# A change to a kernel

A Trainium2 kernel in raw Bass. Each change is traced through the code before it is run; then its result is given, and at the end why.

## The inputs

From the reference program:

~~~python
D_MODEL = 2048
BATCH = 1
SEQ = 256
DEPTH = 1
HEAD_DIM = 128
N_HEADS_A = 8
N_HEADS_B = 8
D_A = N_HEADS_A * HEAD_DIM
D_B = N_HEADS_B * HEAD_DIM
D_MIX = D_A + D_B
IDX_HEADS = 16
IDX_DIM = 64
DSA_TOPK_MAX = 256
MOBA_BLOCK = 256
MOBA_TOPK_MAX = 3
DSA_Q_CHUNK = 64
MOBA_Q_CHUNK = 16
RMS_EPS = 1e-6
NEG_INF = -1e30
COL_WIDTHS = [D_A, D_A, D_A, D_A,
              IDX_HEADS * IDX_DIM, IDX_DIM, IDX_HEADS,
              D_B, D_B, D_B, D_B]
D_IN = sum(COL_WIDTHS)
COL_SPLITS = [int(s) for s in np.cumsum(COL_WIDTHS)[:-1]]
D_MIX_2 = D_MODEL
RWKV_HEAD = 64
RWKV_WIDTH = D_MIX_2 // 2
RWKV_HEADS = RWKV_WIDTH // RWKV_HEAD
DECAY_LORA = 64
AAA_LORA = 64
GATE_LORA = 160
GN_EPS = 64e-5
QK_NOPE = 128
QK_ROPE = 64
V_HEAD = 128
MLA_WIDTH = D_MIX_2 - RWKV_WIDTH
MLA_HEADS = MLA_WIDTH // V_HEAD
Q_LORA = 512
KV_LORA = 512
ROPE_THETA = 10000.0
Q_BLOCK = 128
D_FF = 5632
CONV_W = 3
NORM_EPS = 1e-6
NEG_INF_2 = -1e30
D_IN_2 = sum(IN_SPLITS)
def setup_inputs(seed=0):
    out = dict(first_inputs(seed))
    for name, value in second_inputs(seed + 1).items():
        if name != "x":
            out[name + "_2"] = value
    return out
def setup_inputs(seed=0):
    import zlib
    import numpy as np
    out = dict(_drawn_inputs(seed))
    spreads = {}
    factors = {'b_ada': 5.589,
     'g_norm': 4.218,
     'q_norm_a': 8.0,
     'k_norm_a': 8.0,
     'k_norm_idx': 5.782,
     'q_norm_b': 8.0,
     'k_norm_b': 8.0,
     'rwkv_w2_2': 64.0,
     'rwkv_k_k_2': 27.481,
     'rwkv_gn_w_2': 16.184,
     'rwkv_gn_b_2': 45.61,
     'mla_q_norm_g_2': 8.0,
     'mla_kv_norm_g_2': 5.574,
     'ffn_conv_b_2': 27.61,
     'rwkv_k_a_2': 5.085,
     'rwkv_r_k_2': 3.729,
     'ffn_norm_g_2': 7.636}
    for name, (base, spread) in spreads.items():
        noise = np.random.default_rng([zlib.crc32(name.encode()), seed]).standard_normal(out[name].shape)
        drawn = base * np.exp(spread * noise) if base else spread * noise
        out[name] = jnp.asarray(drawn.astype(out[name].dtype))
    for name, factor in factors.items():
        out[name] = (out[name] * factor).astype(out[name].dtype)
    return out
~~~

## The kernel

This version passes the check below. Parts that the changes do not touch are left out, as marked.

~~~python
from contextlib import ExitStack
from itertools import islice
import numpy as np
import concourse.bass as bass
from concourse import mybir
F32 = mybir.dt.float32
F32R = mybir.dt.float32r
I32 = mybir.dt.int32
ALU = mybir.AluOpType
ACT = mybir.ActivationFunctionType
AX_X = mybir.AxisListType.X
ds = bass.ds
P = 128
L = 256
TT = L // P
D = 2048
# ... lines 17 to 19 left out
D_A = HEADS * DH
# ... lines 21 to 34 left out
N = 64
C = 64
NCH = L // C
# ... lines 38 to 47 left out
VEC = {}
# ... lines 49 to 59 left out
        row = 0
# ... lines 61 to 65 left out
class Chain:
    def __init__(self, eng, sem):
        self.eng, self.sem, self.n, self.i, self.per = eng, sem, 0, None, 0
    def value(self):
        return self.n if self.i is None else self.i * self.per + self.n
    def mark(self, ins):
        ins.then_inc(self.sem, 1)
        self.n += 1
        return ins
    def wait(self):
        self.eng.wait_ge(self.sem, self.value())
# ... lines 77 to 80 left out
        self.i, self.per, self.start = i, per, self.n
# ... lines 82 to 84 left out
class Steps:
    def __init__(self, sem, names):
        self.sem, self.names, self.at = sem, names, 0
    def mark(self, ins, name):
        assert self.names[self.at % len(self.names)] == name, (self.names[self.at % len(self.names)], name)
        self.at += 1
        ins.then_inc(self.sem, 1)
    def again(self, times, names):
        self.at += times * names
    def wait_turn(self, eng, name, step, i, per):
        eng.wait_ge(self.sem, i * per + (step * len(self.names) + (self.names.index(name) + 1)))
    def wait(self, eng, name, step):
        eng.wait_ge(self.sem, step * len(self.names) + (self.names.index(name) + 1))
def build(nc, a, out):
    ctx = ExitStack()
    with ctx:
# ... lines 101 to 104 left out
        BANK = [ctx.enter_context(nc.psum_tensor(f"bank{i}", [P, 512], F32)) for i in range(8)]
# ... lines 106 to 109 left out
        X = sb("X", 0, TT, D)
# ... lines 111 to 115 left out
        YR = sb("YR", 20480, 8, L)
# ... lines 117 to 129 left out
        def at(off, *shape):
            n = int(np.prod(shape))
            assert off + n <= ARENA, (off, n)
            v = arena[:, off:off + n]
            used[0] = off + n
            if len(shape) == 1:
                return v
            names = "abcd"[:len(shape)]
            return v.rearrange(f"p ({' '.join(names)}) -> p {' '.join(names)}",
                               **{m: s for m, s in zip(names[1:], shape[1:])})
        def col(name, j=0, n=1):
            g, row, _ = VEC[name]
# ... lines 142 to 160 left out
        Z1 = at(4096, 2, TT, D_A)
        QT = at(8192, 2, HEADS, L)
        KTT = at(12288, 2, HEADS, L)
# ... lines 164 to 198 left out
        RK = at(7168, 8, L)
        PT2 = at(24224, 2, SPAN)
        CQ = at(9472, 4, LORA)
        YM = at(9472, TT, 1024)
        KPE = at(11520, TT, ROPE)
        CT = at(11648, 8, L)
        QN = at(13696, HEADS, L)
        KN = at(15744, HEADS, L)
# ... lines 207 to 233 left out
        chunk_start = at(25252, L)
        YMT = at(7168, 8, L)
        heads4 = lambda v: v.rearrange("p (q n) -> p q n", q=4)
        heads4x2 = lambda v: v.rearrange("p (q two n) -> p q two n", q=4, two=2)
        LBr, AKr = ([[heads4x2(half1[:, 2048 * par + o + 512 * s_:2048 * par + o + 512 * (s_ + 1)]) for s_ in range(2)]
                     for par in range(2)] for o in (0, 1024))
        BKt = [[half1[:, 4096 + 512 * s_:4096 + 512 * (s_ + 1)] for s_ in range(2)], [at(21504 + 512 * s_, 512) for s_ in range(2)]]
# ... lines 241 to 247 stand in the diff
        low_block, fold_tmp = masks[:, 768:896].rearrange("p (two n) -> p two n", two=2), masks[:, 896:960]
        upto_diag, below = low_block[:, 0, :], low_block[:, 1, :]
        level0 = masks[:, 960:1024]
        I2 = masks[:, 1024:1088]
        head_ones = masks[:, 1088:1216]
        head_cols = head_ones.rearrange("p (h m) -> p h m", h=2)[:, :, 0]
        end_s = small[:, 264:296].rearrange("p (f c) -> p f c", c=NCH)
        mid_s = small[:, 296:328].rearrange("p (f c) -> p f c", c=NCH)
        fac = small[:, 328:360].rearrange("p (f c) -> p f c", c=NCH)
# ... lines 257 to 329 left out
        pe_step, act_step, dve_step = sem("pe_step"), sem("act_step"), sem("dve_step")
        pe_state, act_state, dve_state = sem("pe_state"), sem("act_state"), sem("dve_state")
        pe_new_state, act_tokens = sem("pe_new_state"), sem("act_tokens")
# ... lines 333 to 371 left out
        def attention_act(act, heads, base, S_sb, Pr, PTs, beside=lambda h: None):
# ... lines 373 to 380 left out
            def turn(h):
# ... lines 382 to 384 left out
                act.activation(PTs[:, h % 2, :], BANK[2 + h % 2][:, 0:SPAN], ACT.Copy).then_inc(probsT_taken, 1)
# ... lines 386 to 420 left out
        def load_params(eng, names):
            for name, _ in names:
# ... lines 423 to 496 left out
        def lows_before(n):
            split = [m for m in range(n) if not whole(m)]
            both = sum(shared(m) for m in split)
            return 2 * len(split) - both, both
        def low_part(eng, n, s, more, ready, fine=False):
            w = (s, width_of(n), tiles_of(n))
            eng.wait_ge(hi_ready, more * 2 + (2 * nth(n) + s + 1))
            lo, raw, hi = (half(*v, *w) for v in (low_of(n), raw_of(n), high_of(n)))
            for k in ((slice(0, 1), slice(1, 2)) if fine else (slice(0, 2),)):
                last = eng.tensor_tensor(lo[:, k, :], raw[:, k, :], hi[:, k, :], ALU.subtract)
            last.then_inc(ready, 1)
# ... lines 508 to 524 stand in the diff
        dve_state_names = both("Sum") + both("S")
        def view(tensor, at_slot, width, k=PK):
            return tensor[:, at_slot, :].rearrange("p (k n) -> p k n", k=k)[:, :, 0:width]
        def half(tensor, at_slot, s, width, k):
            return view(tensor, at_slot, width, k)[:, s * k // 2:(s + 1) * k // 2, :]
        @block.sync
        def _(sp):
            def load(n, src, width, k=PK, shift=0):
# ... lines 533 to 571 left out
            sp.dma_start(kin_g, a["k_norm_idx"][0:1, :].to_broadcast([P, IDX_DIM])).then_inc(params_in, 16)
# ... lines 573 to 580 left out
            with sp.Fori(2, 8) as j:
                chunk(n_br, w_in, j * CH, CH, shift=j * PIECES)
            with sp.Fori(0, 8) as j:
# ... lines 584 to 586 left out
            with sp.Fori(0, 4) as i:
# ... lines 588 to 592 left out
            with sp.Fori(0, 6) as i:
# ... lines 594 to 604 left out
            for m, (c, q) in enumerate(WO2_ORDER):
                if m == 1:
                    sp.wait_ge(probsT_ready, 3 * HEADS)
                elif m == 3:
# ... lines 609 to 611 left out
            with sp.Fori(0, FF // CH) as i:
# ... lines 613 to 621 left out
            with sp.Fori(1, FT // PK - 1) as i:
# ... lines 623 to 626 left out
            for n, (t, s) in enumerate(((0, 0), (0, 1), (1, 1))):
                sp.wait_ge(fin_ready, n + 1)
                o = slice(s * D // 2, (s + 1) * D // 2)
# ... lines 630 to 632 left out
        def _(pool):
# ... lines 634 to 655 left out
            def lows(first, end):
                with pool.Fori(0, (end - first) // PIECES) as i:
# ... lines 658 to 668 left out
            own.link(pool.memset(I2, 0.0))
            own.link(pool.memset(head_ones, 0.0))
            own.link(pool.affine_select(out=I2, in_=I2, compare_op=ALU.not_equal, fill=1.0, base=0,
                                        pattern=[[-1, N]], channel_multiplier=1))
            own.link(pool.affine_select(out=I2, in_=I2, compare_op=ALU.not_equal, fill=1.0, base=-N,
                                        pattern=[[-1, N]], channel_multiplier=1))
            for h in range(2):
                own.link(pool.memset(head_ones[h * N:(h + 1) * N, h * N:(h + 1) * N], 1.0))
            own.link(pool.memset(chunk_start, 1.0))
            pool.memset(chunk_start.rearrange("p (c t) -> p c t", t=C)[:, :, 0], 0.0).then_inc(rw_masks, 1)
            R_, K_, V_ = RKV[:, 0:8], RKV[:, 8:16], RKV[:, 16:24]
# ... lines 680 to 694 left out
            for f in range(8):
                ins = pool.tensor_scalar(RK[:, f, :], RK[:, f, :], col("rwkv_r_k_2", f), None, ALU.mult)
            ins.then_inc(rk_ready, 1)
# ... lines 698 to 700 left out
            def fold(dst, src):
                own.link(pool.tensor_tensor(dst, src[:, 0:N], src[:, N:2 * N], ALU.add))
            def half_blocks(dst, compare):
                own.link(pool.affine_select(out=block_tmp, in_=head_ones, compare_op=compare, fill=0.0, base=0,
                                            pattern=[[1, P]], channel_multiplier=-1))
                fold(dst, block_tmp)
            half_blocks(below, ALU.is_gt)
            half_blocks(upto_diag, ALU.is_ge)
            def level_mask(dst, b, odd):
# ... lines 710 to 714 left out
                                            pattern=[[-2 * b, nb], [0, b]], channel_multiplier=1))
                own.link(pool.affine_select(out=v, in_=v, compare_op=ALU.is_ge, fill=0.0, base=at_row + b - 1,
                                            pattern=[[2 * b, nb], [0, b]], channel_multiplier=-1))
                fold(dst, block_tmp)
            level_mask(level0, 1, 0)
            for m in range(LEVELS):
                level_mask(level[m], 1 << m, 1)
            pool.memset(small[:, 508:509], 0.0).then_inc(scan_masks, 1)
# ... lines 723 to 733 stand in the diff
                    D_.wait(pool, f"LB_{s}", c)
                    below_level(1, s, c)
                    if c >= 2:
                        S_.wait(pool, f"U_{s}", c - 2)
                    z = Zi[c % 2][s]
                    L_.mark(pool.tensor_tensor(z, LBr[c % 2][s][:, :, 1, :], level[0].unsqueeze(1).to_broadcast([P, 4, N]),
                                               ALU.mult), f"Zm_{s}")
                    L_.wait(pool, f"Zm_{s}", c)
                    L_.mark(pool.tensor_tensor(z, z, I2.unsqueeze(1).to_broadcast([P, 4, N]), ALU.add), f"Z0_{s}")
                for m in range(2, LEVELS):
# ... lines 744 to 746 left out
            for g in range(4):
                v = head_sel.rearrange("p (h m) -> p h m", h=2)
                own.link(pool.affine_select(out=v, in_=v, compare_op=ALU.not_equal, fill=1.0, base=-32 * g,
                                            pattern=[[-16, 2], [0, N]], channel_multiplier=1))
            pool.memset(small[:, 509:510], 0.0).then_inc(sel_set, 1)
            for g in range(4):
                k = slice(8 + 2 * g, 10 + 2 * g)
# ... lines 754 to 765 left out
        def _(pe):
            def highs(n, s, more=0):
                pe.wait_ge(hi_ready, more * 2 + (2 * nth(n) + s + 1))
            def split(n, k, more=0, pk=PK):
# ... lines 770 to 772 left out
                elif k % (pk // 2) == 0:
                    pe.wait_ge(lo_ready, more * (1 if shared(n) else 2) + (by_pool + k // (pk // 2) + 1))
            def done(k, last, pk=PK):
                if k == pk // 2 - 1:
                    last.then_inc(half_done, 1)
                elif k == pk - 1:
# ... lines 779 to 785 left out
            def high_product(out, hx, kk, t, w, start):
                o = slice(t * P, (t + 1) * P)
# ... lines 788 to 811 left out
            def feat_chunk(n, pair, width, more=0, begin=lambda kk: None, pk=PK):
                for q in range(KT // pk):
                    wh, wl = view(WH, nth(n + q) % 2, width, pk), view(WL, (n + q) % NSLOT, width, pk)
                    for k in range(pk):
# ... lines 816 to 818 left out
                        for f in range(width // P):
                            o = slice(f * P, (f + 1) * P)
# ... lines 821 to 845 left out
            def ada_piece(n, k, bank):
                arrived(n)
                for g in range(4):
                    o = slice(32 * g, 32 * g + 32)
                    last = pe.matmul(bank[o, :], CW[:, k, :], WR[:, n % NSLOT, g * CH:(g + 1) * CH], start=k == 0,
# ... lines 851 to 915 left out
            def to_feature(src, g, first, base, scaled=False):
                bank = BANK[first + (base + g) % 2]
# ... lines 918 to 1205 left out
            def sums_and_gates(h):
                if 2 <= h < 6:
                    bonus_sum(h - 2)
                elif h >= 6:
# ... lines 1210 to 1219 left out
            P_ = Steps(pe_step, pe_names)
            A_, D_, L_ = Steps(act_step, act_names), Steps(dve_step, dve_names), Steps(pool_step, pool_names)
            S_, AS_, DS_ = Steps(pe_state, pe_state_names), Steps(act_state, act_state_names), Steps(dve_state, dve_state_names)
            N_, B_ = Steps(pe_new_state, both("S")), Steps(act_tokens, both("BK"))
            halves = (slice(0, N), slice(N, P))
            swapped = halves[::-1]
            chunk_of = lambda v, c: v[:, :, c * C:(c + 1) * C]
            def each(s, bank, c0, width, *terms, swap=False, qs=range(4)):
                o = BANK[4 * s + bank][:, c0:c0 + 4 * width].rearrange("p (q n) -> p q n", q=4)
                for q in qs:
                    for n, (x, y) in enumerate(terms):
                        for h, to in zip(halves, swapped if swap else halves):
                            yield pe.matmul(o[to, q, :], x(h, q), y(h, q), start=(n == 0), stop=(n == len(terms) - 1))
            def four(*where, **how):
                for last in each(*where, **how):
                    pass
                return last
            def in_turn(one, other, ratio=1):
                other_last = None
                for last in one:
                    for other_last in islice(other, ratio):
                        pass
                for other_last in other:
                    pass
                return last, other_last
# ... lines 1245 to 1248 left out
            def of_pair(v):
                return lambda h, q: v[h, q, :]
            unit = lambda h, q: I2[h, :]
            def state_part(name, s, c, qs=range(4)):
                par = c % 2
                ak = lambda i: (lambda h, q: AKr[par][s][h, q, i, :])
                lb = lambda i: (lambda h, q: LBr[par][s][h, q, i, :])
                tok = lambda i: (lambda h, q: BKt[par][s][h, (4 * i + q) * N:(4 * i + q + 1) * N])
                r_, a_ = of_set(chunk_of(RA[:, 0], c), s), of_set(chunk_of(KKn, c), s)
                state, u, v = of_pair(ST[par][s]), of_pair(Us[s]), of_pair(Vp[par][s])
                if name == "P1":
                    return each(s, 2, 0, N, *([(a_, state)] if c else []), (ak(1), v), swap=True, qs=qs)
                if name == "U":
                    return each(s, 2, 4 * N, N, (of_pair(Zi[par][s]), of_pair(P1[s])), swap=True, qs=qs)
# ... lines 1263 to 1268 stand in the diff
                    if c >= 1:
                        DS_.wait(pe, f"S_{s}", c - 1)
                        AS_.wait(pe, f"Y_{s}", c - 1)
                    else:
# ... lines 1273 to 1279 stand in the diff
                    B_.wait(pe, f"BK_{s}", c + 1)
# ... lines 1281 to 1295 stand in the diff
                a_, b_, k_, v_ = (chunk_of(v, c) for v in (KKn, Bv, RKV[:, 8:16], RKV[:, 16:24]))
                for s in range(2):
                    lb = each(s, 0, 0, 2 * C, (of_set(b_, s), of_set_ra(c, s)))
                    if c == 0:
                        for last in lb:
                            pass
                    else:
                        state_wait("P1", s, c - 1)
                        last, p1_last = in_turn(lb, state_part("P1", s, c - 1), ratio=1 if c == 1 else 2)
                    P_.mark(last, f"LB_{s}")
                    if c >= 1:
# ... lines 1307 to 1313 stand in the diff
                    if c == 0:
                        for last in ak:
                            pass
                    else:
                        state_wait("U", s, c - 1)
                        last, u_last = in_turn(ak, state_part("U", s, c - 1))
                    P_.mark(last, f"AK_{s}")
                    if c >= 1:
                        S_.mark(u_last, f"U_{s}")
# ... lines 1323 to 1331 stand in the diff
                        for last in state_part("S", s, c - 1):
                            pass
                        N_.mark(last, f"S_{s}")
# ... lines 1335 to 1380 stand in the diff
                    for last in state_part(name, s, NCH - 1):
                        pass
                    S_.mark(last, f"{name}_{s}")
            for s in range(2):
                AS_.wait(pe, f"Y_{s}", NCH - 1)
            pe.wait_ge(g_copied, 4)
            for g in range(4):
# ... lines 1388 to 1394 left out
            def y_spread():
                pe.wait_ge(y_rstd_sq, 1)
                pe.wait_ge(sel_set, 1)
                for g in range(4):
                    o = slice(32 * g, 32 * g + 32)
# ... lines 1400 to 1454 left out
            with pe.Fori(1, FF // CH) as i:
                gate_up(i)
            def down(g, first, final, more=0):
                pe.wait_ge(a_ready, more + (g + 1))
                for c in range(4):
# ... lines 1460 to 1463 left out
                    for s in range(2):
                        ks = range(s * PK // 2, (s + 1) * PK // 2)
                        highs(n, s, more * PIECES)
                        for k in ks:
                            for t in range(TT):
                                o = slice(t * P, (t + 1) * P)
# ... lines 1470 to 1480 left out
            with pe.Fori(0, 4) as i:
# ... lines 1482 to 1485 left out
            for t in range(TT):
                o = slice(t * P, (t + 1) * P)
# ... lines 1488 to 1497 left out
        def _(act):
            own = Chain(act, act_chain_s)
            act.dma_start(c_rows[0:KT, :], a["c"][0].rearrange("(a n) -> a n", n=P)).then_inc(c_in, 16)
            for t in range(TT):
                act.dma_start(X[:, t, :], a["x"][0, t * P:(t + 1) * P, :]).then_inc(x_in, 16)
            def high(n, more=0, first=lambda s: None):
                for s in range(2):
# ... lines 1505 to 1515 left out
                    act.activation(half(WH, nth(n) % 2, *w), half(WR, n % NSLOT, *w), ACT.Copy).then_inc(hi_ready, 1)
# ... lines 1517 to 1521 left out
            def read_chunk(n, pair, dsts, func=ACT.Copy, more=0, width=CH, parts=P):
                act.wait_ge(piece_done, more + (n + PIECES))
                for t, dst in enumerate(dsts):
                    act.activation(dst, BANK[2 * pair + t][0:parts, 0:width], func).then_inc(act_took, 1)
# ... lines 1526 to 1530 left out
            for t in range(TT):
                act.activation(XN[t], X[:, t, :], ACT.Square, accum_out=ss[:, t:t + 1]).then_inc(ssq_ready, 1)
# ... lines 1533 to 1535 left out
            act.activation(XN[1], X[:, 1, :], ACT.Copy, scale=rstd[:, 1:2]).then_inc(xn_ready, 1)
            def take_in(g):
                act.wait_ge(xT_ready, g + 1)
                act.activation(xT[:, 2 * g:2 * g + 2, :].rearrange("p f n -> p (f n)"), BANK[TURN_BANK[g]][:, :],
                               ACT.Copy).then_inc(xT_taken, 2)
# ... lines 1541 to 1554 left out
            def take_split(hf, groups, base, ht, n, gains=None, biases=None):
                for g in range(groups):
# ... lines 1557 to 1561 left out
                    for f in range(2):
                        k = 2 * g + f
                        src = BANK[4 + (base + g) % 2][:, f * L:(f + 1) * L]
                        if biases:
                            ins = act.activation(hf[:, g % 2, f, :], src, ACT.Identity, bias=biases[k], scale=gains[k])
                        else:
                            ins = act.activation(hf[:, g % 2, f, :], src, ACT.Copy, scale=gains[k] if gains else 1.0)
                        ins.then_inc(xT_taken, 1)
                high(n + 3)
            for e in range(8):
# ... lines 1572 to 1575 left out
                act.activation(mod_row, BANK[0][:, :], ACT.Copy).then_inc(row_took, 1)
# ... lines 1577 to 1580 left out
                if e == 7:
                    act.wait_ge(piece_done, key_at(3) + 1)
                    act.activation(KIT, BANK[1][:, 0:L], ACT.Copy).then_inc(kiT_taken, 1)
# ... lines 1584 to 1589 left out
            def take_stage(i):
                act.wait_ge(half_done, nth(pair_at(7, i)) + 1)
                for t in range(TT):
                    act.activation(stage[:, i, t, :], BANK[2 + t][:, :], ACT.Copy).then_inc(act_took, 1)
            def take_queries(j):
                act.wait_ge(piece_done, pair_at(7, j) + 1)
                for t in range(TT):
                    act.activation(QI[:, 4 * j + 2 * t:4 * j + 2 * t + 2, :].rearrange("p a n -> p (a n)"),
                                   BANK[4 + 2 * j + t][:, :], ACT.Copy).then_inc(act_took, 1)
# ... lines 1599 to 1602 left out
            def take_heads(b, c):
                act.wait_ge(headT_ready, b * 4 + c + 1)
                dst = QT if c < 2 else KTT
# ... lines 1606 to 1611 left out
            for t in range(TT):
                act.activation(KI[:, t, :], BANK[0][:, t * P:t * P + KW], ACT.Copy).then_inc(act_took, 1)
# ... lines 1614 to 1623 left out
            act.activation(KB.rearrange("p a n -> p (a n)"), BANK[4][:, :], ACT.Copy).then_inc(kb_ready, 1)
# ... lines 1625 to 1661 left out
            act.dma_start(gate_row, a["b_ada"][0:1, 2 * D:3 * D].to_broadcast([P, D])).then_inc(bgate_in, 16)
            def take_y(g):
                act.wait_ge(xT_ready, 8 + g + 1)
                act.activation(HH[:, 2 * g:2 * g + 2, :].rearrange("p k n -> p (k n)"), y_bank(g)[:, :],
                               ACT.Copy).then_inc(xT_taken, 2)
            def gate_then_high(h):
                if h in Y_TURNS:
                    take_y(Y_TURNS.index(h))
                if h == 2 * HEADS - 1:
                    act.wait_ge(piece_done, n_gate + KT)
                    act.activation(gate_sum, BANK[0][:, :], ACT.Copy).then_inc(row_took, 1)
# ... lines 1673 to 1681 left out
            def squares(c, junk, base):
                for t in range(TT):
                    act.wait_ge(x_updated, base + 2 * c + t + 1)
                    act.activation(junk[:, t, c * CH:(c + 1) * CH], X[:, t, c * CH:(c + 1) * CH], ACT.Square,
# ... lines 1686 to 1711 left out
            for j in range(3):
                rest_then_next(n_c + PIECES * j)
                act.wait_ge(piece_done, n_c + PIECES * (j + 1))
                for t in range(TT):
                    for (b0, b1), which, (c0, c1) in C_PARTS[j]:
                        dst = KPE[:, t, :] if which == 2 else CQ[:, 2 * which + t, c0:c1]
                        ins = act.activation(dst, BANK[2 * (2, 1, 2)[j] + t][:, b0:b1], ACT.Copy, scale=rstd[:, t:t + 1])
                    ins.then_inc(act_took, 1)
# ... lines 1720 to 1734 left out
            def low_rank_out(r):
# ... lines 1736 to 1739 left out
                dst, bias = ((Lw, "rwkv_w0_2"), (Bv, "rwkv_a0_2"))[r // 4]
                for f in range(2):
                    k = 2 * (r % 4) + f
                    act.activation(dst[:, k, :], BANK[r][:, f * L:(f + 1) * L], ACT.Sigmoid,
# ... lines 1744 to 1752 left out
            for part in range(4):
                dst, o = (QN, KN)[part // 2], 4 * (part % 2)
                act.wait_ge(lora_ready, part + 1)
                for t in range(TT):
                    act.activation(dst[:, o + 2 * t:o + 2 * t + 2, :].rearrange("p a n -> p (a n)"), BANK[t][:, :],
                                   ACT.Copy, scale=scale if part < 2 else 1.0).then_inc(act_took, 1)
                act.wait_ge(piece_done, n_uq + 2 * (part + 1))
                for t in range(TT):
                    if part < 2:
                        act.activation(QPE[:, t, part * 256:(part + 1) * 256], BANK[2 + t][:, 0:256], ACT.Copy,
                                       scale=scale).then_inc(act_took, 1)
                    else:
                        act.activation(VM[:, t, (part - 2) * CH:(part - 1) * CH], BANK[2 + t][:, :],
                                       ACT.Copy).then_inc(act_took, 1)
# ... lines 1767 to 1769 left out
                elif part == 1:
# ... lines 1771 to 1774 left out
                elif part == 2:
# ... lines 1776 to 1782 left out
            def gate_out(g):
# ... lines 1784 to 1789 left out
                act.activation(G[:, 2 * g:2 * g + 2, :].rearrange("p f n -> p (f n)"), BANK[g % 2][:, :],
                               ACT.Copy).then_inc(g_copied, 1)
# ... lines 1792 to 1794 left out
            for g in range(4):
                act.wait_ge(xT_ready, 31 + g + 1)
                act.activation(YMT[:, 2 * g:2 * g + 2, :].rearrange("p f n -> p (f n)"), BANK[4 + (31 + g) % 2][:, :],
                               ACT.Copy).then_inc(xT_taken, 2)
            P_, A_ = Steps(pe_step, pe_names), Steps(act_step, act_names)
            S_, AS_ = Steps(pe_state, pe_state_names), Steps(act_state, act_state_names)
            B_ = Steps(act_tokens, both("BK"))
# ... lines 1802 to 1807 stand in the diff
                    dst = {"P1": P1[s], "U": Us[s], "Y": YR[:, 4 * s:4 * s + 4, c * C:(c + 1) * C]}[name]
                    S_.wait(act, f"{name}_{s}", c)
                    AS_.mark(act.activation(dst, heads4(BANK[4 * s + 2][:, c0:c0 + 4 * N]), ACT.Copy), f"{name}_{s}")
            flat4 = lambda v: v.rearrange("p q n -> p (q n)")
            for c in range(NCH):
# ... lines 1813 to 1821 stand in the diff
                            B_.mark(act.activation(BKt[c % 2][s], BANK[4 * s + 2][:, :], ACT.Copy), f"BK_{s}")
                if c >= 1:
                    take_state("Y", c - 1)
# ... lines 1825 to 1833 stand in the diff
                act.wait_ge(y_centred, g + 1)
                act.activation(YQ[:, 2 * g:2 * g + 2, :], YR[:, 2 * g:2 * g + 2, :], ACT.Square).then_inc(y_sq, 1)
            high(n_wo2 + 1)
            act.wait_ge(y_var, 1)
            sqrt_of(y_scale, y_scale).then_inc(y_rstd_sq, 1)
            high(n_wo2 + 2)
            for g in range(4):
# ... lines 1841 to 1859 left out
            act.dma_start(fg_row, a["final_norm_g_2"].rearrange("(o n) -> o n", o=1).to_broadcast([P, D])).then_inc(fg_in, 16)
# ... lines 1861 to 1868 left out
            with act.Fori(1, FF // CH) as i:
                gate_up(i)
            with act.Fori(0, FT // PK - 1) as i:
                rest_then_next(n_dn, i * PIECES)
            for n in (n_end - 2, n_end - 1):
                for s in range(2):
                    act.wait_ge(last_in, 32)
                    w = (s, CH, PK)
                    act.activation(half(*high_of(n), *w), half(*raw_of(n), *w), ACT.Copy).then_inc(hi_ready, 1)
            sqrt_of(small[:, 500:501], rstd[:, 0:1])
            for t in range(TT):
                for c in range(4):
                    act.wait_ge(x_updated, 16 + 4 * t + c + 1)
                    act.activation(XJ[:, t, c * CH:(c + 1) * CH], X[:, t, c * CH:(c + 1) * CH], ACT.Square,
# ... lines 1883 to 1887 left out
            act.activation(XN3[:, 1, 0:D // 2], XN3[:, 1, 0:D // 2], ACT.Copy, scale=rstd[:, 1:2]).then_inc(fin_act, 1)
# ... lines 1889 to 1891 left out
        def _(dve):
            own = Chain(dve, dve_chain_s)
            def inverse_mean(dst, src, width, eps=EPS):
                own.link(dve.tensor_scalar(dst, src, 1.0 / width, eps, ALU.mult, ALU.add))
                return dve.reciprocal(dst, dst)
# ... lines 1897 to 1907 left out
            def split_one(hf, g, base, first, hx=HX):
                k = slice(first + 2 * g, first + 2 * g + 2)
# ... lines 1910 to 1915 left out
            def spread_c(dst):
                dve.tensor_copy(dst, cs.unsqueeze(2).to_broadcast([P, KT, 32])).then_inc(c_wide, 1)
# ... lines 1918 to 1924 left out
            dve.tensor_scalar(XN[0], X[:, 0, :], rstd[:, 0:1], None, ALU.mult).then_inc(xn_ready, 1)
# ... lines 1926 to 1931 left out
            def columns(e):
                o = slice(2 * e, 2 * e + 2)
# ... lines 1934 to 1939 left out
            def scaled_split(g):
                k = slice(2 * g, 2 * g + 2)
# ... lines 1942 to 1948 left out
            def sum_up(e, c):
# ... lines 1950 to 1952 left out
                for t in range(TT):
                    if e == 0:
                        ins = dve.tensor_copy(qsum[:, c, t, :], BANK[2 + t][:, :])
                    else:
                        ins = dve.tensor_tensor(qsum[:, c, t, :], qsum[:, c, t, :], BANK[2 + t][:, :], ALU.add)
                    ins.then_inc(qsum_took, 1)
# ... lines 1959 to 1980 left out
            def choose_keys():
                for s in range(16):
# ... lines 1983 to 1986 left out
                    for f in range(2):
# ... lines 1988 to 1991 left out
                        else:
                            ins = dve.scalar_tensor_tensor(out=sc, in0=r, scalar=wt, in1=sc, op0=ALU.mult, op1=ALU.add)
                            if f == 1:
                                ins.then_inc(relu_used, 1)
# ... lines 1996 to 2116 left out
            gm, rm, _ = VEC["rwkv_mu_2"]
# ... lines 2118 to 2120 left out
            def add_halves(dst, bank, ready):
                dve.tensor_reduce(dst, BANK[bank][:, :].rearrange("p (h n) -> p n h", h=2), AX_X, ALU.add).then_inc(ready, 1)
# ... lines 2123 to 2134 left out
            def rotate(dst, src, t, heads, emit=None):
                sn = ang[:, 0, t, :].unsqueeze(1).to_broadcast([P, heads, 32])
                cn = ang[:, 1, t, :].unsqueeze(1).to_broadcast([P, heads, 32])
# ... lines 2138 to 2142 left out
                return (dve.tensor_tensor(dst[:, :, 0:32], tmp[0], tmp[1], ALU.subtract),
                        dve.tensor_tensor(dst[:, :, 32:64], tmp[2], tmp[3], ALU.add))
# ... lines 2145 to 2155 left out
            with dve.Fori(0, 3) as i:
# ... lines 2157 to 2170 left out
            R_, K_, V_ = RKV[:, 0:8], RKV[:, 8:16], RKV[:, 16:24]
# ... lines 2172 to 2174 left out
            for f in range(8):
                ins = dve.tensor_scalar(KKn[:, f, :], K_[:, f, :], col("rwkv_k_k_2", f), None, ALU.mult)
            ins.then_inc(kk_raw, 1)
# ... lines 2178 to 2186 left out
            own.link(dve.tensor_tensor(e4, e4, small[:, 296:328].unsqueeze(2).to_broadcast([P, 32, C]), ALU.subtract))
            own.link(dve.tensor_tensor(fac, end_s, mid_s, ALU.subtract))
            own.link(dve.tensor_tensor(fac[:, :, 0:NCH - 1], fac[:, :, 0:NCH - 1], mid_s[:, :, 1:NCH], ALU.add))
# ... lines 2190 to 2219 left out
            def decayed(h):
# ... lines 2221 to 2223 left out
                elif h == 4:
# ... lines 2225 to 2233 left out
            P_, D_ = Steps(pe_step, pe_names), Steps(dve_step, dve_names)
            N_, DS_ = Steps(pe_new_state, both("S")), Steps(dve_state, dve_state_names)
            four = lambda m: m.unsqueeze(1).to_broadcast([P, 4, N])
            blocks = low_block.unsqueeze(1).to_broadcast([P, 4, 2, N])
            bank4 = lambda s, b: heads4(BANK[4 * s + b][:, 0:4 * N])
            dve.wait_ge(scan_masks, 1)
            for c in range(NCH):
                par = c % 2
                for s in range(2):
                    P_.wait(dve, f"LB_{s}", c)
                    D_.mark(dve.tensor_tensor(LBr[par][s], heads4x2(BANK[4 * s][:, :]), blocks, ALU.mult), f"LB_{s}")
                for s in range(2):
                    P_.wait(dve, f"L_{s}", c)
                    D_.mark(dve.tensor_tensor(T2[s], bank4(s, 3), four(level0), ALU.mult), f"L_{s}")
                    D_.wait(dve, f"L_{s}", c)
                    D_.mark(dve.tensor_tensor(Xi[s], T2[s], four(I2), ALU.add), f"X0_{s}")
# ... lines 2250 to 2274 stand in the diff
                dve.wait_ge(y_sum, g + 1)
                dve.scalar_tensor_tensor(out=two(YR, g), in0=BANK[g][:, :], scalar=-1.0 / N, in1=two(YR, g),
                                         op0=ALU.mult, op1=ALU.add).then_inc(y_centred, 1)
            dve.wait_ge(y_sum, 5)
            own.link(dve.tensor_scalar(y_scale, BANK[0][:, :], 1.0 / N, GN_EPS, ALU.mult, ALU.add))
            dve.reciprocal(y_scale, y_scale).then_inc(y_var, 1)
            dve.wait_ge(bonus_took, 4)
# ... lines 2282 to 2287 left out
            for g in range(4):
                dve.wait_ge(y_scaled, 2 * (g + 1))
                own.link(dve.tensor_tensor(two(YR, g), two(YR, g), two(BV, g), ALU.add))
                k = slice(2 * g, 2 * g + 2)
# ... lines 2292 to 2294 left out
            for c in range(4):
                dve.wait_ge(piece_done, n_wo2 + WO2_END[c])
                for t in range(TT):
                    xc = X[:, t, c * CH:(c + 1) * CH]
# ... lines 2299 to 2351 left out
            with dve.Fori(0, FF // CH - 1) as i:
# ... lines 2353 to 2360 left out
            with dve.Fori(0, 4) as i:
# ... lines 2362 to 2371 left out
            def last_x(t, c):
                dve.wait_ge(last_done, 4 * t + c + 1)
                xc = X[:, t, c * CH:(c + 1) * CH]
# ... lines 2375 to 2379 left out
            def last_scale(t, s):
                o = slice(s * D // 2, (s + 1) * D // 2)
                dve.scalar_tensor_tensor(out=XN3[:, t, o], in0=X[:, t, o], scalar=rstd[:, t:t + 1], in1=fg_row[:, o],
# ... lines 2383 to 2393 left out
            dve.tensor_tensor(XN3[:, 1, 0:D // 2], X[:, 1, 0:D // 2], fg_row[:, 0:D // 2], ALU.mult).then_inc(fin_gained, 1)
# ... lines 2395 to 2418 left out
~~~

## The check

Each version is built for the chip and then run in the instruction-level simulator with its race detector on. The run must end, and the outputs must be finite and agree with the reference within bounds. A version can fail by a data race, a semaphore race, a deadlock, NaN or inf, wrong values, a read of memory that it has not written, or a refusal by the build. The simulator fills memory that was never written with NaN and refuses most reads of bytes that still belong to an earlier tile.

## Change 1, to the kernel above

~~~diff
--- before.py
+++ after.py
@@ -241,7 +241,7 @@
         Zi = [[at(22528 + 512 * par + 256 * s_, 4, N) for s_ in range(2)] for par in range(2)]
         Vp = [[at(15360 + 512 * par + 256 * s_, 4, N) for s_ in range(2)] for par in range(2)]
         Xi, T2, P1, Us = ([at(16384 + 512 * i + 256 * s_, 4, N) for s_ in range(2)] for i in range(4))
-        LM = [[at(18432 + 1280 * s_ + 256 * i, 4, N) for i in range(3)] for s_ in range(2)]
+        LM = [[at(18432 + 1280 * s_ + 256 * i, 4, N) for i in range(2)] for s_ in range(2)]
         ST = [[at(o + 256 * s_, 4, N) for s_ in range(2)] for o in (20992, 19200)]
         level = [masks[:, N * i:N * (i + 1)] for i in range(6)]
         block_tmp = level0T
@@ -508,17 +508,16 @@
         LEVELS = 6
         def both(*names):
             return [f"{n}_{s}" for s in range(2) for n in names]
-        def xz_names(m):
-            return [f"{w}{m}_{s}" for s in range(2) for w in ("XZ" if m < LEVELS - 1 else "Z")]
+        def quarters(*names, of=range(4)):
+            return [f"{n}_{g}" for g in of for n in names]
         levels_pe, levels_dve, levels_act = [], [], []
-        for m in range(1, LEVELS):
-            if m >= 2:
-                levels_pe += both(f"T{m}") + (both("V") if m == LEVELS - 1 else []) + xz_names(m)
-            levels_dve += both(f"T{m}") + both(f"Z{m}")
-            levels_act += both(f"X{m}" if m < LEVELS - 1 else "V")
-        pe_names = both("LB") + both("L") + both("AK") + both("T1") + xz_names(1) + both("BK") + levels_pe
-        act_names = levels_act
-        dve_names = both("LB") + both("L", "X0") + both("AK") + levels_dve
+        for m in range(2, LEVELS):
+            levels_pe += quarters(f"T{m}") + quarters(f"X{m}", f"Z{m}")
+            levels_dve += quarters(f"T{m}") + quarters(f"Z{m}", of=(0, 1))
+            levels_act += (quarters(f"X{m}") if m < LEVELS - 1 else []) + quarters(f"Z{m}", of=(2, 3))
+        pe_names = both("LB") + both("L") + both("AK") + both("T1") + both("X1", "Z1") + both("BK") + levels_pe + both("V")
+        act_names = quarters("X1") + quarters("Z1", of=(2, 3)) + levels_act + both("V")
+        dve_names = both("LB") + both("L", "X0") + both("AK") + both("T1") + quarters("Z1", of=(0, 1)) + levels_dve
         pool_names = both("M1", "Zm", "Z0") + both("M2") + both("M3") + both("M4") + both("M5")
         pe_state_names = both("P1") + both("U") + both("Y")
         act_state_names = both("P1") + both("U") + both("Y")
@@ -723,11 +722,11 @@
             P_, S_ = Steps(pe_step, pe_names), Steps(pe_state, pe_state_names)
             D_, L_ = Steps(dve_step, dve_names), Steps(pool_step, pool_names)
             def below_level(m, s, c):
-                if m in (3, 4):
-                    P_.wait(pool, f"T{m - 1}_{s}", c)
-                elif c >= 1:
-                    P_.wait(pool, f"T{4 if m == 2 else m}_{s}", c - 1)
-                L_.mark(pool.tensor_tensor(LM[s][min(m - 1, 1) if m < 5 else 2], LBr[c % 2][s][:, :, 1, :],
+                if m == 1 and c >= 1:
+                    P_.wait(pool, f"T1_{s}", c - 1)
+                elif m >= 3 or (m == 2 and c >= 1):
+                    P_.wait(pool, f"T{m - 1 if m >= 3 else LEVELS - 1}_{2 * s + 1}", c if m >= 3 else c - 1)
+                L_.mark(pool.tensor_tensor(LM[s][min(m - 1, 1)], LBr[c % 2][s][:, :, 1, :],
                                            level[m].unsqueeze(1).to_broadcast([P, 4, N]), ALU.mult), f"M{m}_{s}")
             for c in range(NCH):
                 for s in range(2):
@@ -1263,6 +1262,8 @@
                 if name == "Y":
                     return each(s, 2, 0, N, *([(state, r_)] if c else []), (u, lb(0)), (v, ak(0)), qs=qs)
                 return each(s, 2, 0, N, (tok(0), u), (tok(1), v), qs=qs)
+            def taken_z(g, c):
+                (D_, A_)[g // 2].wait(pe, f"Z{LEVELS - 1}_{g}", c)
             def state_wait(name, s, c):
                 if name == "P1":
                     A_.wait(pe, f"V_{s}", c)
@@ -1273,7 +1274,8 @@
                         B_.wait(pe, f"BK_{s}", c)
                 elif name == "U":
                     AS_.wait(pe, f"P1_{s}", c)
-                    D_.wait(pe, f"Z{LEVELS - 1}_{s}", c)
+                    taken_z(2 * s, c)
+                    taken_z(2 * s + 1, c)
                 elif name == "S":
                     AS_.wait(pe, f"U_{s}", c)
                 elif c < NCH - 1:
@@ -1281,15 +1283,21 @@
                 else:
                     AS_.wait(pe, f"U_{s}", c)
             def level_t(m, s):
-                return each(s, 3, 0, N, (of_pair(LM[s][min(m - 1, 1) if m < 5 else 2]), of_pair(Xi[s])), swap=m > 1)
-            def level_xz(m, s, c):
+                j, g = (0, s) if m == 1 else (1, s % 2)
+                set_, bank, qs = (s, 3, range(4)) if m == 1 else (s // 2, (3, 1)[g], range(2 * g, 2 * g + 2))
+                return four(set_, bank, 0, N, (of_pair(LM[set_][j]), of_pair(Xi[set_])), swap=m > 1, qs=qs)
+            def first_xz(s, c):
                 z, t2 = of_pair(Zi[c % 2][s]), of_pair(T2[s])
-                if m < LEVELS - 1:
-                    x_last, z_last = in_turn(each(s, 0, 0, N, (z, t2), swap=m > 1), each(s, 1, 0, N, (t2, z), swap=m == 1))
-                    P_.mark(x_last, f"X{m}_{s}")
-                    P_.mark(z_last, f"Z{m}_{s}")
-                else:
-                    P_.mark(four(s, 1, 0, N, (t2, z)), f"Z{m}_{s}")
+                x_last, z_last = in_turn(each(s, 0, 0, N, (z, t2)), each(s, 1, 0, N, (t2, z), swap=True))
+                P_.mark(x_last, f"X1_{s}")
+                P_.mark(z_last, f"Z1_{s}")
+            def level_xz(g, c):
+                s, qs = g // 2, range(2 * (g % 2), 2 * (g % 2) + 2)
+                z, t2 = of_pair(Zi[c % 2][s]), of_pair(T2[s])
+                x_last, z_last = in_turn(each(s, (0, 2)[g % 2], 0, N, (z, t2), swap=True, qs=qs),
+                                         each(s, (3, 1)[g % 2], 0, N, (t2, z), qs=qs))
+                P_.mark(x_last, f"X2_{g}")
+                P_.mark(z_last, f"Z2_{g}")
             pe.wait_ge(ops_ready, 5)
             pe.wait_ge(scan_masks, 1)
             for c in range(NCH):
@@ -1307,7 +1315,7 @@
                         S_.mark(p1_last, f"P1_{s}")
                 for s in range(2):
                     if c >= 1:
-                        D_.wait(pe, f"T{LEVELS - 1}_{s}", c - 1)
+                        taken_z(2 * s, c - 1)
                     P_.mark(four(s, 3, 0, C, (of_set(a_, s), of_set(b_, s))), f"L_{s}")
                 for s in range(2):
                     ak = each(s, 1, 0, 2 * C, (of_set(k_, s), of_set_ra(c, s)))
@@ -1323,9 +1331,7 @@
                 for s in range(2):
                     L_.wait(pe, f"M1_{s}", c)
                     D_.wait(pe, f"X0_{s}", c)
-                    for last in level_t(1, s):
-                        pass
-                    P_.mark(last, f"T1_{s}")
+                    P_.mark(level_t(1, s), f"T1_{s}")
                 if c >= 1:
                     for s in range(2):
                         state_wait("S", s, c - 1)
@@ -1335,46 +1341,37 @@
                 for s in range(2):
                     L_.wait(pe, f"Z0_{s}", c)
                     D_.wait(pe, f"T1_{s}", c)
-                    level_xz(1, s, c)
+                    first_xz(s, c)
                 for s in range(2):
                     if c >= 1:
                         DS_.wait(pe, f"Sum_{s}", c - 1)
                     four(s, 2, 0, N, (of_set(b_, s), unit))
                     P_.mark(four(s, 2, 4 * N, N, (of_set(k_, s), unit)), f"BK_{s}")
-                with pe.Fori(0, LEVELS - 3) as i:
-                    for s in range(2):
-                        L_.wait_turn(pe, f"M2_{s}", c, i, 2)
-                        A_.wait_turn(pe, f"X1_{s}", c, i, 2)
+                for s in range(2):
+                    B_.wait(pe, f"BK_{s}", c)
+                with pe.Fori(0, LEVELS - 2) as i:
+                    for g in range(4):
+                        if g % 2 == 0:
+                            L_.wait_turn(pe, f"M2_{g // 2}", c, i, 2)
+                        (D_, A_)[g // 2].wait_turn(pe, f"Z1_{g}", c, i, 6)
+                        A_.wait_turn(pe, f"X1_{g}", c, i, 6)
                         pe.sem_inc(level_begun, 1)
-                        for last in level_t(2, s):
-                            pass
-                        P_.mark(last, f"T2_{s}")
-                    for s in range(2):
-                        D_.wait_turn(pe, f"T2_{s}", c, i, 4)
+                        P_.mark(level_t(2, g), f"T2_{g}")
+                    for g in range(4):
+                        D_.wait_turn(pe, f"T2_{g}", c, i, 6)
                         pe.sem_inc(level_begun, 1)
-                        level_xz(2, s, c)
-                P_.again(LEVELS - 4, 6)
-                for s in range(2):
-                    L_.wait(pe, f"M{LEVELS - 1}_{s}", c)
-                    A_.wait(pe, f"X{LEVELS - 2}_{s}", c)
-                    t = level_t(LEVELS - 1, s)
-                    if c == 0:
-                        for last in t:
-                            pass
-                    else:
-                        state_wait("Y", s, c - 1)
-                        last, _ = in_turn(t, state_part("Y", s, c - 1, range(2)))
-                    P_.mark(last, f"T{LEVELS - 1}_{s}")
+                        level_xz(g, c)
+                P_.again(LEVELS - 3, 12)
                 if c >= 1:
                     for s in range(2):
-                        for last in state_part("Y", s, c - 1, range(2, 4)):
+                        taken_z(2 * s + 1, c)
+                        state_wait("Y", s, c - 1)
+                        for last in state_part("Y", s, c - 1):
                             pass
                         S_.mark(last, f"Y_{s}")
                 for s in range(2):
+                    taken_z(2 * s + 1, c)
                     P_.mark(four(s, 0, 0, N, (of_set(v_, s), unit)), f"V_{s}")
-                for s in range(2):
-                    D_.wait(pe, f"T{LEVELS - 1}_{s}", c)
-                    level_xz(LEVELS - 1, s, c)
             for name in ("P1", "U", "Y"):
                 for s in range(2):
                     state_wait(name, s, NCH - 1)
@@ -1802,6 +1799,11 @@
             def take(name, s, c, bank, c0, dst):
                 P_.wait(act, f"{name}_{s}", c)
                 A_.mark(act.activation(dst, BANK[4 * s + bank][:, c0:c0 + dst.shape[1]], ACT.Copy), f"{name}_{s}")
+            def take_quarter(name, m, g, c, dst):
+                s, h = g // 2, slice(2 * (g % 2), 2 * (g % 2) + 2)
+                bank = {"X": 0, "Z": 1}[name] if m == 1 else {"X": (0, 2), "Z": (3, 1)}[name][g % 2]
+                P_.wait(act, f"{name}{m}_{s if m == 1 else g}", c)
+                A_.mark(act.activation(dst[:, h, :], heads4(BANK[4 * s + bank][:, 0:4 * N])[:, h, :], ACT.Copy), f"{name}{m}_{g}")
             def take_state(name, c):
                 for s in range(2):
                     c0 = 4 * N if name == "U" else 0
@@ -1813,9 +1815,12 @@
                 if c >= 1:
                     take_state("P1", c - 1)
                     take_state("U", c - 1)
-                for m in range(1, LEVELS - 1):
-                    for s in range(2):
-                        take(f"X{m}", s, c, 0, 0, flat4(Xi[s]))
+                for m in range(1, LEVELS):
+                    if m < LEVELS - 1:
+                        for g in range(4):
+                            take_quarter("X", m, g, c, Xi[g // 2])
+                    for g in (2, 3):
+                        take_quarter("Z", m, g, c, Zi[c % 2][1])
                     if m == 1:
                         for s in range(2):
                             P_.wait(act, f"BK_{s}", c)
@@ -1825,9 +1830,9 @@
                 for s in range(2):
                     take("V", s, c, 0, 0, flat4(Vp[c % 2][s]))
             take_state("P1", NCH - 1)
+            take_state("U", NCH - 1)
             for g in range(4):
                 act.activation(HH[:, 8 + 2 * g:10 + 2 * g, :], YMT[:, 2 * g:2 * g + 2, :], ACT.Copy).then_inc(y_hi, 1)
-            take_state("U", NCH - 1)
             take_state("Y", NCH - 1)
             high(n_wo2)
             for g in range(4):
@@ -2250,25 +2255,35 @@
                 for s in range(2):
                     P_.wait(dve, f"AK_{s}", c)
                     D_.mark(dve.tensor_tensor(AKr[par][s], heads4x2(BANK[4 * s + 1][:, :]), blocks, ALU.mult), f"AK_{s}")
-                for m in range(1, LEVELS):
+                for s in range(2):
+                    P_.wait(dve, f"T1_{s}", c)
+                    D_.mark(dve.tensor_tensor(T2[s], bank4(s, 3), four(I2), ALU.add), f"T1_{s}")
+                if c >= 1:
+                    new, old = ST[c % 2], ST[(c - 1) % 2]
                     for s in range(2):
-                        P_.wait(dve, f"T{m}_{s}", c)
-                        D_.mark(dve.tensor_tensor(T2[s], bank4(s, 3), four(I2), ALU.add), f"T{m}_{s}")
-                    if m == 1 and c >= 1:
-                        new, old = ST[c % 2], ST[(c - 1) % 2]
-                        for s in range(2):
-                            N_.wait(dve, f"S_{s}", c - 1)
-                            ins = (dve.tensor_copy(new[s], bank4(s, 2)) if c == 1 else
-                                   dve.tensor_tensor(new[s], bank4(s, 2), old[s], ALU.add))
-                            DS_.mark(ins, f"Sum_{s}")
+                        N_.wait(dve, f"S_{s}", c - 1)
+                        ins = (dve.tensor_copy(new[s], bank4(s, 2)) if c == 1 else
+                               dve.tensor_tensor(new[s], bank4(s, 2), old[s], ALU.add))
+                        DS_.mark(ins, f"Sum_{s}")
+                P_.wait(dve, "Z1_0", c)
+                for g in range(2):
+                    h = slice(2 * g, 2 * g + 2)
+                    D_.mark(dve.tensor_copy(Zi[par][0][:, h, :], bank4(0, 1)[:, h, :]), f"Z1_{g}")
+                if c >= 1:
                     for s in range(2):
-                        P_.wait(dve, f"Z{m}_{s}", c)
-                        D_.mark(dve.tensor_copy(Zi[par][s], bank4(s, 1)), f"Z{m}_{s}")
-                    if m == 1 and c >= 1:
-                        for s in range(2):
-                            DS_.wait(dve, f"Sum_{s}", c - 1)
-                            DS_.mark(dve.tensor_tensor(new[s], new[s], fac[:, 4 * s:4 * s + 4, c - 1:c].to_broadcast([P, 4, N]),
-                                                       ALU.mult), f"S_{s}")
+                        DS_.wait(dve, f"Sum_{s}", c - 1)
+                        DS_.mark(dve.tensor_tensor(new[s], new[s], fac[:, 4 * s:4 * s + 4, c - 1:c].to_broadcast([P, 4, N]),
+                                                   ALU.mult), f"S_{s}")
+                for m in range(2, LEVELS):
+                    for g in range(4):
+                        s, h = g // 2, slice(2 * (g % 2), 2 * (g % 2) + 2)
+                        P_.wait(dve, f"T{m}_{g}", c)
+                        D_.mark(dve.tensor_tensor(T2[s][:, h, :], bank4(s, (3, 1)[g % 2])[:, h, :],
+                                                  I2.unsqueeze(1).to_broadcast([P, 2, N]), ALU.add), f"T{m}_{g}")
+                    for g in range(2):
+                        h = slice(2 * g, 2 * g + 2)
+                        P_.wait(dve, f"Z{m}_{g}", c)
+                        D_.mark(dve.tensor_copy(Zi[par][0][:, h, :], bank4(0, (3, 1)[g])[:, h, :]), f"Z{m}_{g}")
             def two(v, g):
                 return fl(v[:, 2 * g:2 * g + 2, :])
             for g in range(4):
~~~

### Trace

1. Hunks, in order.
- `LM`: three tiles per set become two.
- Name lists: `quarters`, new `pe_names`, `act_names`, `dve_names`.
- Pool `below_level`: new waits, `LM[s][min(m-1,1)]`.
- `taken_z` added, used in `state_wait("U")`.
- `level_t`, `first_xz`, `level_xz`: quarters g; T and Z in set-banks 3/1, X in 0/2.
- L waits on `taken_z`; T1 marked directly.
- PE: BK wait, `Fori` of 4 trips, then Y, then V.
- ACT: `take_quarter`; Z for g=2,3; tail U moved before the `HH` copies.
- DVE: T1, Sum, Z1_0/1, S, levels by quarter.

2. Do marks match the lists? PE: 14 names up to BK_1, 4×12 level names, V_0, V_1: 64. The body marks T2_0..3, X2_0, Z2_0, …, Z2_3 (12); `again(3, 12)` gives 14+12+36=62, so V_0 is next. ACT: X1_0..3, Z1_2, Z1_3, six each for m=2..4, Z5_2, Z5_3, V: 28, emitted in that order. DVE: 12 up to Z1_1, then 4×6: 36, emitted likewise.

3. `wait_turn` values, chunk 0. DVE Z1_0=11; i=1 gives 17=Z2_0, i=3 gives 29=Z4_0. DVE T2_0=13; i=3 gives 31=T5_0. ACT X1_0=1; i=3 gives 19=X4_0. ACT Z1_2=5; i=3 gives 23=Z4_2. Pool M2_0=7; i=3 gives 13=M5_0. X5 has no ACT mark and no trip asks for it. Each semaphore has a single incrementing engine.

4. Banks, trip i=0, set s. The Trainium skill, "PSUM — Partial Sum Buffer", states that two engines on one bank × quadrant collide even at disjoint columns, so whole banks are checked.
- T2_{2s} writes bank 3: its last reader is DVE T1_s, waited by `D_.wait(pe, f"T1_{s}", c)`.
- T2_{2s+1} writes bank 1, read by both Z1 quarters: waited at g=2s and g=2s+1, both ahead of it.
- X2_{2s} writes bank 0, read by X1_{2s} and X1_{2s+1}: both waited in the T loop.
- X2_{2s+1} writes bank 2: covered by the new `B_.wait(pe, f"BK_{s}", c)`.
- Z2_g writes the bank that DVE read for T2_g: `D_.wait_turn(pe, f"T2_{g}", ...)`.

5. Trips i=1..3. T{m}_g waits Z{m-1}_g (same bank) and X{m-1}_g, which frees the X bank as well. Banks 7 and 5 are read by DVE (T) and ACT (Z) in turn, with a PE write between them that waits on the one and is waited on by the other. ACT and DVE never share a bank at one time.

6. Row tiles. The same page warns that writes from different row tiles into one bank × quadrant collide. That arises where `swap` changes within a bank. T (swap) to Z (plain), Z to the next T, X1 to X2 and BK to X2 all have a reader wait between them. X5 (swap) has no reader: is Y (bank 2, plain) or V (bank 0, plain) exposed? Both follow `taken_z(2 * s + 1, c)`, which follows PE's Z5_{2s+1}. The Trainium skill, "TensorE: Matmul & The Clock Gate", states that matmuls complete in program order, so X5_{2s} and X5_{2s+1} are finished. In the loop the interleaved X and Z use banks 0/3 or 2/1, never the same.

7. Removed waits across the chunk edge.
- L(c) into bank 3: the old T5 wait is replaced by `taken_z(2 * s, c - 1)`, now the last reader.
- AK(c) into bank 1: `state_wait("U")` takes both Z5 quarters before the lazy `ak` generator emits.
- LB(c) into bank 0: `A_.wait(pe, f"V_{s}", c)` for chunk c−1.
- P1 into bank 2: `AS_.wait(pe, f"Y_{s}", c - 1)`; for P1(0) the last reader X4_{2s+1} was waited in trip 3.
- V into bank 0: reader X4_{2s} was waited in trip 3.

8. SBUF hazards.
- `LM[s][1]`: M{m} waits T{m-1}_{2s+1}, the later of its two readers; M2 of c≥1 waits T5_{2s+1} of c−1. `LM[s][0]` waits T1_s of c−1. PE waits M at even g, which also covers g+1. No index 2 remains. Extents 18432–18944 and 19712–20224 clear `ST[1]` at 19200–19712.
- `Zi`: the copy waits Z{m}_g; `in_turn` ends on the z matmul, after the last x matmul that reads `z`. ACT's first write to `Zi[.][1]` waits PE Z1_1, which follows `L_.wait(pe, "Z0_1")`. Pool's rewrite at c≥2 waits U(c−2), which waited both Z5 copies.
- `Xi`: X{m}_g follows T{m}_g on PE; DVE's X0 follows L(c), after T5(c−1), which waited ACT's X4.
- `T2`: the DVE write waits T{m}_g, later on PE than Z{m-1}_g.
- Y(c−1) reads `ST`, `Us`, `LBr`, `AKr`, `Vp` of parity c−1; their next writers wait on PE marks of chunk c+1.

9. Values and legality. Swap flags equal the old ones: T `m > 1`, X swapped from level 2, Z swapped at level 1 only. Quarter q lands at columns 64q; readers slice `[:, h, :]` with the same q pair and the same bank tuple. T, X and Z are single-term groups with `start` set, so no partial sum is cleared; Y's terms for one q stay consecutive. M5 now goes to `LM[s][1]`, which trip 3 reads. The X5 product is unused. New ACT and DVE operands have one fp32 PSUM input at most, and Pool touches no PSUM. Every quarter of `Xi`, `Zi` and `T2` is written whole by X0, Z0 and T1 before a read.

10. Deadlock? PE's trip needs M{m}_s (needs T{m-1}, issued a trip earlier), Z and X of the previous level, and T{m}_g from DVE, which stands before DVE's Z{m}. ACT takes BK before X2, and PE waits BK after issuing it. ACT's Z5_3 stands before its Y take, DVE's Z5_1 before the next LB. DVE's Sum waits S(c−1), issued right after T1. Pool lines 744 to 746 are left out. In the tail, U(3) needs only P1(3) and Z5; the `HH` copies move later on ACT and no printed state wait needs `y_hi`.

11. Counts. `level_begun` now rises 8×4×4=128 instead of 48; no printed line waits on it, and any user is left out. `pe_step` ends at 256 instead of 152; this stays open and carries no verdict.

12. Weighing. No printed line leaves an access unordered, a count wrong or a cycle closed. The riskiest new access is Y and V writing over the unread, swapped X5 in banks 2 and 0, closed by `taken_z(2 * s + 1, c)`; next is X2 into bank 2, closed by the BK wait. What remains open lies in step 11 and the lines left out. The version should pass.

Verdict before the run: it passes the check (chance of passing: 85 in 100).

### Result

The version passed the check. It also gave the right result on a Trainium2 chip.

## Why change 1 passed

A near version failed with a data race:

~~~text
PsumBankConflict: PSUM bank conflict (core 0): PE WRITE(bank2) and the earlier PE WRITE(bank2) both use PSUM bank 2, partitions 0-31, and nothing orders them: the earlier instruction is PE instruction #5044 and engine PE is only synchronized with PE instructions through #5029. PSUM collision: two Tensor Engine matmuls from different row tiles (stationary operands at SBUF partitions 64 and 0, tiling mode 64x64) write the same PSUM bank quadrant (partitions 0-63 and 0-63) without ordering. The PE array runs different row tiles of one tiling mode concurrently; on trn2 this is NRT error 1004 (PSUM_COLLISION) at 4 or more fp32 columns per matmul and silently wrong sums at 1-2 columns.
[cut]
~~~

From that version to this one:

~~~diff
--- before.py
+++ after.py
@@ -1365,4 +1365,5 @@
                 if c >= 1:
                     for s in range(2):
+                        taken_z(2 * s + 1, c)
                         state_wait("Y", s, c - 1)
                         for last in state_part("Y", s, c - 1):
~~~

The level loop runs its last trip with the same body, so PE still writes X5, which no engine reads. For g=1, `each(s, (0, 2)[g % 2], 0, N, (z, t2), swap=True, qs=qs)` sends the row tile at partition 64 into partitions 0-63 of bank 2. Y then writes those partitions unswapped, from the row tile at partition 0.

The message gives the deciding rule, the one that step 6 used: different row tiles of one tiling mode may not write one bank quadrant at once, so queue order alone is not enough and a wait that covers the earlier write, or an explicit drain, must stand between them.

`state_wait("Y", s, c - 1)` waits only for BK of chunk c, which precedes the loop. The added `taken_z(2 * s + 1, c)` waits for the copy of Z5_{2s+1}, whose matmul is last in `in_turn`, so both X5 quarters of that set are finished.

Without it the near version reports bank 2, stationary operands at partitions 64 and 0, and PE synchronised through #5029 only. The message does not name the pair, but the code fixes it. The missing wait uncovers only the Y matmuls, and the Y of bank 2 is Y_0. The swapped write left unordered in that bank is X5_1. The numbers fit: T5_3 is the last PE mark that PE has waited for through DVE, and the last X5_1 matmul from partition 64 is the 15th matmul after it (8 for g=0, then the 7th for g=1), the distance from #5029 to #5044. Bank 6 has the same exposure by the code; no message shows it. V in bank 0 has its own `taken_z` in both versions.

The trace in hindsight. Step 6 decided it: it asked whether Y or V meets the unread, swapped X5 and closed on `taken_z(2 * s + 1, c)`, the one line the near version lacks.

Two slips, neither changing the outcome:
- Step 8, "`Us` … of parity c−1": `Us[s]` has one copy per set; ACT's U take waits for a PE mark issued after Y.
- Step 9, `T2` written by "T1 before a read": X0 reads it earlier, after DVE's `L_{s}` write. The same holds for `Zi`: Z0 itself reads `z`, after Pool's `Zm_{s}` write.

The counts 64, 28, 36, 128/48 and 256/152 recount correctly. Step 10 rested on left-out Pool lines, step 11 on unseen `level_begun` users. The pass and the chip run settle both, and `pe_step` reaching 256.

To carry over. When a peeled last level is folded into a loop and leaves a matmul result that nobody reads, check the next PE write to that PSUM bank: if it comes from another row tile, a semaphore wait that follows the unread write must precede it.
